# A change to a kernel

A Trainium2 kernel in Tile. Each change is traced through the code before it is run; then its result is given, and at the end why.

## The inputs

From the reference program:

~~~python
D_MODEL = 2048
BATCH = 1
SEQ = 256
DEPTH = 1
GRID_W = 64
CTX_LEN = 256
D_MIX = D_MODEL
HG_WIDTH = D_MIX // 2
HG_HEADS = 8
HG_DK = HG_WIDTH // HG_HEADS
HG_DV = HG_WIDTH // HG_HEADS
HG_CHUNK = 64
RG_WIDTH = D_MIX - HG_WIDTH
RG_BLOCKS = 8
RG_BW = RG_WIDTH // RG_BLOCKS
RG_CONV = 4
RG_C = 8.0
FFN_CONV = 3
D_FF = 11 * D_MODEL // 4
N_PROJ = 5 * HG_WIDTH + 2 * RG_WIDTH
EPS = 1e-6
kernel_name = "hybrid_hgrn2_rglru_dit_trunk"
_first_inputs = setup_inputs
_narrow_inputs = setup_inputs
~~~

The reference program's inputs, by name, type and shape:

~~~text
x: float32 [1, 256, 2048]
c: float32 [1, 2048]
ctx: float32 [1, 256, 2048]
c_ctx: float32 [2048]
w_mod: float32 [1, 2048, 12288]
b_mod: float32 [1, 12288]
norm_g: float32 [1, 4, 2048]
w_in: float32 [1, 2048, 7168]
hg_lower_bounds: float32 [1, 2, 1024]
hg_norm_g: float32 [1, 1024]
rg_conv_w: float32 [1, 4, 1024]
rg_conv_b: float32 [1, 1024]
rg_wa: float32 [1, 2, 8, 128, 128]
rg_ba: float32 [1, 2, 1024]
rg_wx: float32 [1, 2, 8, 128, 128]
rg_bx: float32 [1, 2, 1024]
rg_lambda: float32 [1, 2, 1024]
w_out: float32 [1, 2048, 2048]
ffn_w_up: float32 [1, 2048, 11264]
ffn_conv_w: float32 [1, 3, 11264]
ffn_conv_b: float32 [1, 11264]
ffn_w_down: float32 [1, 5632, 2048]
~~~

## The kernel

This version passes the check below. Parts that the changes do not touch are left out, as marked.

~~~python
from contextlib import ExitStack
import numpy as np
import concourse.bass as bass
import concourse.tile as tile
from concourse import mybir
from concourse._compat import with_exitstack
F32 = mybir.dt.float32
F32R = mybir.dt.float32r
U8 = mybir.dt.uint8
AF = mybir.ActivationFunctionType
OP = mybir.AluOpType
PSUM = bass.MemoryType.PSUM
D = 2048
KC = D // 128
T = 256
NH = 8
DFF = 11 * D // 4
NJ = DFF // 128
GW = 64
GR = T // GW
EPS = 1e-6
_SM = {}
# ... lines 23 to 27 left out
SMALL = _off
EARLY = [("rx", 0), ("rx", 1), ("rx", 2), ("zf", 0), ("zb", 0), ("v", 0)]
ORDER = [("q", 0), ("zf", 1), ("zb", 1), ("rx", 3), ("v", 1), ("q", 1),
# ... lines 31 to 37 left out
BASE = {"q": 0, "zf": 8, "zb": 16, "v": 24, "g": 32, "rx": 40, "rg": 48}
# ... lines 39 to 57 left out
):
    nc = tc.nc
    ctx.enter_context(tc.manual_schedule())
    pe, act, dve, pool = nc.tensor, nc.scalar, nc.vector, nc.gpsimd
    def sub(t, off, dims):
        return bass.AP(tensor=t.tensor, offset=t.offset + off, ap=[list(t.ap[0])] + dims)
    cp = ctx.enter_context(tc.tile_pool(name="cp", bufs=1))
    wp = ctx.enter_context(tc.tile_pool(name="wp", bufs=1))
    mp = ctx.enter_context(tc.tile_pool(name="mp", bufs=2))
    psm = ctx.enter_context(tc.tile_pool(name="psm", bufs=3, space=PSUM))
    psl = ctx.enter_context(tc.tile_pool(name="psl", bufs=2, space=PSUM))
    pss = ctx.enter_context(tc.tile_pool(name="pss", bufs=1, space=PSUM))
    psx = ctx.enter_context(tc.tile_pool(name="psx", bufs=1, space=PSUM))
    def mbank():
        return psm.tile([128, 512], F32, name="mb", tag="mb")
    def lbank():
        return psl.tile([128, 512], F32, name="lv", tag="lv")
    turn = {"s": 0}
    def sbank(which=None):
        if which is None:
            which = turn["s"] = 1 - turn["s"]
        return pss.tile([128, 512], F32, name="sd", tag=f"sd{which}")
    def xbank():
        return psx.tile([128, 512], F32, name="xb", tag="xb")
    sm = cp.tile([128, SMALL], F32, name="sm")
    nc.sync.dma_start(sm, small)
    def P(name, k=0, n=1):
        o = _SM[name] + k
        return sm[:, o:o + n]
    ident = cp.tile([128, 128], F32, name="ident")
    masks = cp.tile([128, 7, 128], U8, name="masks")
    sel = cp.tile([4, 2], F32, name="sel")
    ones = cp.tile([128, 1], F32, name="ones")
    dve.memset(ones, 1.0)
    entries = []
    gens = []
    halves = []
    fetched, ring = {}, {}
    state = {"next": 0, "split": 0, "fetch": 0}
    H = 1024
    LATER = object()
    BACK = ("rg_all", "mod2_all", "mod2_sum", "norms", "mix_gen", "transposes", "gate2", "second_norm", "gate_rows",
            "first_norm")
    RING = 3
    DEPTH = 4
    LEAD = 2
    def add_entry(**e):
        e["half0"] = len(halves)
        e["nh"] = e.get("nh", 2)
        halves.extend((len(entries), h) for h in range(e["nh"]))
        entries.append(e)
    def fetch(upto=None):
        while state["fetch"] < (upto or len(entries)):
            j = state["fetch"]
            if j >= RING:
                e = entries[j - RING]
                if state["next"] <= j - RING if e["nh"] == 0 else state["split"] < e["half0"] + e["nh"]:
                    return
            fetched[j] = wp.tile([128, D], F32, name="wf", tag="wf", bufs=RING)
            n = entries[j]["nh"] * H or D
            nc.sync.dma_start(fetched[j][:, :n], entries[j]["src"])
            state["fetch"] += 1
    def split_to(k, lo=dve):
        while state["split"] <= min(k, len(halves) - 1):
            j, h = halves[state["split"]]
            if j not in fetched or (entries[state["next"]]["nh"] == 0 and j > state["next"] + 1):
                return
            wh = wp.tile([128, H], F32R, name="wh", tag="wh", bufs=DEPTH)
            wl = wp.tile([128, H], F32R, name="wl", tag="wl", bufs=DEPTH)
            w = fetched[j][:, h * H:(h + 1) * H]
            if entries[j].get("hi") == "dve":
                dve.tensor_copy(wh, w)
            else:
                act.activation(wh, w, AF.Copy)
            lo.tensor_tensor(wl, w, wh.bitcast(F32), op=OP.subtract)
            ring[state["split"]] = (wh, wl)
            state["split"] += 1
            fetch()
    def step(which=None):
        later = []
        for g in which or list(gens):
            try:
                if next(g) is LATER:
                    later.append(g)
            except StopIteration:
                gens.remove(g)
        for g in later:
            try:
                next(g)
            except StopIteration:
                gens.remove(g)
    def alive(*names):
        return [g for g in gens if g.__name__ in names]
    def drain():
        while gens:
            step()
    def run(upto):
        while state["next"] < upto:
            i = state["next"]
            e = entries[i]
            for name in e.get("after", ()):
                while alive(name):
                    step(alive(name))
            for c in range(e["nt"]):
                split_to(e["half0"] + c * e["nh"] // e["nt"] + LEAD)
                if "pre" in e:
                    e["pre"](c)
                step()
                e["mm"](c, (lambda h: ring[e["half0"] + h]) if e["nh"] else fetched[i])
            if e.get("done"):
                e["done"]()
            state["next"] += 1
            fetch()
    def run_group(n):
        i = state["next"]
        ps = [entries[i + b]["view"]() for b in range(n)]
        for kc in range(KC):
            for b in range(n):
                k = entries[i + b]["half0"]
                entries[i + b]["mmk"](ps[b], kc, lambda h: ring[k + h], kc)
        for b in range(n):
            entries[i + b]["done"]()
        state["next"] += n
    def tasks_after(gen):
        gens.insert(sum(g.__name__ not in BACK for g in gens), gen)
    def add_s1(src, h, n, after, view=None, hi="act", order=range(KC)):
        box = {}
        nt = n // 128
        per = KC // nt
        def start():
            box["ps"] = mbank()[:, :n] if view is None else view()
            return box["ps"]
        def mmk(ps, kc, get, i):
            wh, wl = get(kc // 8)
            w = slice(kc % 8 * 128, (kc % 8 + 1) * 128)
            hh, hl = h["hh"][:, kc, :n], h["hl"][:, kc, :n]
            pe.matmul(ps, wh[:, w], hh, start=(i == 0), stop=False)
            pe.matmul(ps, wh[:, w], hl, start=False, stop=False)
            pe.matmul(ps, wl[:, w], hh, start=False, stop=(i == KC - 1))
        def mm(c, get):
            if c == 0:
                start()
            for i in range(c * per, (c + 1) * per):
                mmk(box["ps"], order[i], get, i)
        def done():
            g = after(box["ps"])
            if g is not None:
                tasks_after(g)
        add_entry(src=src, nt=nt, mm=mm, mmk=mmk, view=start, done=done, hi=hi)
    pre = ExitStack()
    hp = tc.tile_pool(name="hp", bufs=1, side="right")
    hpool = hp.__enter__()
    h1 = {"hh": hpool.tile([128, KC, 512], F32R, name="hh"), "hl": hpool.tile([128, KC, 512], F32R, name="hl")}
    lp_ = tc.tile_pool(name="oyp", bufs=1)
    oyp = lp_.__enter__()
    oy = oyp.tile([128, KC, T], F32, name="oy")
    ot, yt = oy[:, :NH, :], oy[:, NH:, :]
    tp = pre.enter_context(tc.tile_pool(name="tp", bufs=1))
    xt = [oy.rearrange("p (k a) t -> p k (a t)", a=2), tp.tile([128, KC // 2, 512], F32, name="xt")]
    def xk(kc, n=1):
        h, k = divmod(kc, KC // 2)
        return xt[h][:, k:k + n, :] if n > 1 else xt[h][:, k, :]
    mod1 = {}
    def add_mod1(g, q, after, whole):
        rows = 2 if whole else 4
        def mm(c, get):
            if q == 0:
                mod1["ps"] = sbank(g // 4)
            ps = mod1["ps"][0:rows, :]
            for k in range(4):
                if whole:
                    pe.matmul(ps, cs[:, :, 4 * q + k], get[:, k * 512:(k + 1) * 512],
                              start=(q == 0 and k == 0), stop=(q == 3 and k == 3))
                    continue
                wh, wl = get(k // 2)
                cc = c4[:, 4 * q + k, :]
                s = slice(k % 2 * 512, (k % 2 + 1) * 512)
                pe.matmul(ps, cc, wh[:, s], start=(q == 0 and k == 0), stop=False)
                pe.matmul(ps, cc, wl[:, s], start=False, stop=(q == 3 and k == 3))
        def done():
            if q == 3:
                tasks_after(after(mod1["ps"], sel if rows == 4 else ident[0:2, 0:2]))
        add_entry(src=wmod[g, q], nt=1, nh=0 if whole else 2, mm=mm, done=done)
    s1 = cp.tile([128, 2, KC], F32, name="s1")
    sh1 = cp.tile([128, 2, KC], F32, name="sh1")
    def mod1_sums(ps, sel):
        n = sel.shape[0]
        sb = tp.tile([4, 512], F32, name="msb", tag="msb", bufs=2)[0:n, :]
        act.activation(sb, ps[0:n, :], AF.Copy)
        yield
        if n == 4:
            yield
        for j in range(4):
            pe.matmul(ps[:, 2 * j:2 * j + 2], sb[:, j * 128:(j + 1) * 128], sel, start=True, stop=True)
        yield
        return ps[:, 0:8].rearrange("p (j w) -> p w j", w=2)
    def mod1_shift(g):
        def gen(ps, sel):
            v = yield from mod1_sums(ps, sel)
            b = P("bm", 4 * g, 4)[:, None, :].to_broadcast([128, 2, 4])
            dve.tensor_tensor(sh1[:, :, 4 * g:4 * g + 4], v, b, op=OP.add)
        return gen
    def mod1_scale(g):
        def h1_gen(ps, sel):
# ... lines 262 to 267 left out
            if g:
                yield
            while not xdone:
                yield
            for kc in range(4 * g, 4 * g + 4):
                f = tp.tile([128, 512], F32, name="hf", tag="hf", bufs=2)
                for w in range(2):
                    t = slice(w * 256, (w + 1) * 256)
                    act.activation(h1["hh"][:, kc, t], xk(kc)[:, t], AF.Identity,
                                   bias=sh1[:, w, kc:kc + 1], scale=s1[:, w, kc:kc + 1])
                    (pool if 0 < g < 3 else dve).tensor_scalar(
                        f[:, t], xk(kc)[:, t], s1[:, w, kc:kc + 1], sh1[:, w, kc:kc + 1], op0=OP.mult, op1=OP.add)
                dve.tensor_tensor(h1["hl"][:, kc, :], f, h1["hh"][:, kc, :].bitcast(F32), op=OP.subtract)
                if kc % 2:
                    yield
# ... lines 283 to 285 left out
    def add_early(g, third):
        def mm(c, get):
            wh, wl = get(0)
            b = 2 * third + c
            if g == 0:
                early[b] = (mbank, mbank, mbank, lbank, lbank, xbank)[b]()
            for k in range(4):
                kc = 4 * g + k
                w = slice(c * 512 + k * 128, c * 512 + (k + 1) * 128)
                pe.matmul(early[b], wh[:, w], h1["hh"][:, kc, :], start=(kc == 0), stop=False)
                pe.matmul(early[b], wh[:, w], h1["hl"][:, kc, :], start=False, stop=False)
                pe.matmul(early[b], wl[:, w], h1["hh"][:, kc, :], start=False, stop=(kc == KC - 1))
        def done():
            if g == 3:
                for b in range(2 * third, 2 * third + 2):
                    name, i = EARLY[b]
                    tasks_after(rx_raw(i, early[b]) if name == "rx" else raw(name, early[b]))
        add_entry(src=wearly[g, third], nt=2, nh=1, mm=mm, done=done, after=("h1_gen",))
    due = iter((15, 17, 19, 23, 25, 27, 29, 31, 32, 32, 32, 32))
    todo = [(g, third) for g in range(4) for third in range(3)]
    n = next(due)
    for i in range(32):
        g, q = divmod(i, 4)
        g, kind = divmod(g, 2)
        add_mod1(4 * kind + g, q, (mod1_shift, mod1_scale)[kind](g), i < 16)
        while todo and n == i + 1:
            add_early(*todo.pop(0))
            n = next(due, None)
    n_start = len(entries)
    afters = {
        "rx": lambda b, ps: rx_raw(b, ps), "rg": lambda b, ps: rgate_gen(b, ps), "zf": lambda h, ps: z_gen(h, 0, ps),
        "zb": lambda h, ps: z_gen(h, 1, ps), "v": lambda h, ps: v_gen(h, ps), "q": lambda h, ps: q_gen(h, ps),
        "g": lambda h, ps: g_gen(h, ps)}
    for i, (name, b) in enumerate(ORDER):
        add_s1(win[i], h1, 512 if name in ("rx", "zf", "zb", "v") else 256,
               lambda ps, name=name, b=b: afters[name](b, ps), hi="dve" if name == "rg" else "act")
    n_close = len(entries) - 2
    n_g = len(entries)
    mix = {}
    last = [0, 1, 2, 3, 4, 5, 8, 9, 10, 11, 12, 13, 14, 15, 6, 7]
    for n in range(KC):
        add_s1(wout[n], mix, 256, lambda ps, n=n: out_gen(n, ps), order=last if n == 0 else range(KC))
    n_out = len(entries)
    h2 = {}
    upbox = {}
    def up_view(j, half):
        def f():
            upbox[j, half] = (mbank, lbank)[half]()[:, :T + 2]
            return upbox[j, half]
        return f
    for j in range(NJ):
        add_s1(wup[j], h2, T + 2, lambda ps: None, view=up_view(j, 0))
        add_s1(wup[NJ + j], h2, T + 2, lambda ps, j=j: up_gen(j), view=up_view(j, 1))
    n_up = len(entries)
    dn = {}
    def down_mm(half, kc, tb, wh, wl, ns=(0, 1)):
        ah, al = dn[half * NJ + kc]
        t = slice(tb * 128, (tb + 1) * 128)
        for a, w, first, last in ((ah, wh, True, False), (ah, wl, False, False), (al, wh, False, True)):
            for n in ns:
                s = slice(n * 512, (n + 1) * 512)
                pe.matmul(dn["ps" + str(half)][tb * 2 + n], a[:, t], w[:, s],
                          start=(kc == 0 and first), stop=(kc == NJ - 1 and last))
    def add_down(half, u):
        def mm(c, get):
            kc = 2 * u + c
            if u == 0 and c == 0:
                dn["ps" + str(half)] = [lbank(), lbank(), sbank(), sbank()] if half == 0 else \
                    [xbank(), mbank(), mbank(), mbank()]
            last = u >= NJ // 2 - 2 and half == 1
            if not last:
                for tb in range(2):
                    down_mm(half, kc, tb, *get(c))
                dn.pop(half * NJ + kc)
            elif u == NJ // 2 - 2:
                dn["w", c] = get(c)
            else:
                for ns in (((0, 1),), ((0,), (1,)))[c]:
                    for k in range(4):
                        down_mm(half, NJ - 4 + k, c, *(dn["w", k] if k < 2 else get(k - 2)), ns)
                    for n in ns:
                        final(c, n)
        def pre(c):
            k = half * NJ + 2 * u + c + 2
            if k < 2 * NJ:
                act_split(k)
        def done():
            if u == NJ // 2 - 1:
                if half == 0:
                    tasks_after(down_gen())
        add_entry(src=wdn[half, u], nt=2, mm=mm, done=done, pre=pre)
    for half in range(2):
        for u in range(NJ // 2):
            add_down(half, u)
    nc.sync.dma_start(sel, sel_d)
    fetch()
    def load_x(q):
        nc.sync.dma_start(xk(4 * q, 4), xs[:, 4 * q:4 * q + 4, :])
    load_x(0)
    nc.sync.dma_start(ident, ident_d)
    mf32 = tp.tile([128, 7 * 128], F32, name="mf32")
    cs = cp.tile([128, 2, KC], F32, name="cs")
    c4 = cp.tile([128, KC, 4], F32R, name="c4")
    sg = tp.tile([128, 32], F32, name="csg")
# ... lines 390 to 395 left out
    lb = cp.tile([128, 2 * NH], F32, name="lb")
    oml = cp.tile([128, 2 * NH], F32, name="oml")
    sp4, sp8 = P("c", 0, 16), P("c", 16, 16)
    def gate_consts():
        ss_ = tp.tile([128, 16], F32, name="lbs")
        se = tp.tile([128, 16], F32, name="lbe")
        sr = tp.tile([128, 16], F32, name="lbr")
        la = tp.tile([128, 16], F32, name="la")
        lu = tp.tile([128, 16], F32, name="lu")
        lz = tp.tile([128, 16], F32, name="lz")
        lp = tp.tile([128, 16], F32, name="lp")
# ... lines 407 to 433 left out
    dummy = cp.tile([128, 1], F32, name="dummy")
    def sqrt_table():
        act.activation(dummy, ones, AF.Sqrt)
    def rsqrt(dst, src, scale, t1, t2):
        dve.tensor_scalar(t1, src, scale, EPS, op0=OP.mult, op1=OP.add)
        act.activation(t2, t1, AF.Sqrt)
        dve.reciprocal(dst, t2)
        dve.tensor_tensor(t2, dst, dst, op=OP.mult)
        dve.scalar_tensor_tensor(t2, t2, -0.5, t1, op0=OP.mult, op1=OP.mult)
        dve.scalar_tensor_tensor(dst, t2, 1.5, dst, op0=OP.add, op1=OP.mult)
    rq = cp.tile([128, 3, 16], F32, name="rq")
    def token_sums(sqs, nb, bank=sbank):
        ps = bank()
        for b in range(nb):
            for i, sq in enumerate(sqs):
                pe.matmul(ps[:, b:b + 1], sq[:, b * 128:(b + 1) * 128], ones,
                          start=(i == 0), stop=(i == len(sqs) - 1))
        return ps[:, :nb]
    def spread(cols, nb, bank=sbank):
        ps = bank()
        for b in range(nb):
            pe.matmul(ps[:, b * 128:(b + 1) * 128], cols[:, b:b + 1].to_broadcast([128, 128]), ident,
                      start=True, stop=True)
        return ps[:, :nb * 128]
    xdone = []
    def first_norm():
        qs = tp.tile([128, 2, 512], F32, name="qs0")
        for q in range(4):
            if q < 3:
                load_x(q + 1)
            for i in range(4 * q, 4 * q + 4, 2):
                sq = tp.tile([128, 2, 512], F32, name="sq", tag="sq", bufs=2)
# ... lines 466 to 482 left out
        rb0 = tp.tile([128, 512], F32, name="rb0")
        act.activation(rb0, pb, AF.Copy)
        for kc in range(KC):
# ... lines 486 to 490 left out
    def raw(name, ps):
        o = {"zf": 0, "zb": 512, "v": 1024}[name]
        act.activation(oyf[:, o:o + 512], ps, AF.Copy)
        raws[name] = oyf[:, o:o + 512]
        return
        yield
    fdone = set()
    def rx_raw(b, ps):
        if b < 7:
            o = {0: 8, 1: 6, 2: 14, 3: 12, 4: 6, 5: 14, 6: 6}[b] * T
            t = oyf[:, o:o + 512]
        else:
            while NH - 1 not in fdone:
                yield
            t = hq.tile([128, 2, 512], F32, name="f", tag="f", bufs=1)[:, 0, :]
        act.activation(raster(t[:, :T]), colmaj(ps[:, :T]), AF.Copy)
        act.activation(t[:, T:], ps[:, T:], AF.Copy)
        rgsrc[b] = t
    def raster(t):
        return t.rearrange("p (r w) -> p w r", r=GR)
    def colmaj(t):
        return t.rearrange("p (w r) -> p w r", r=GR)
# ... lines 513 to 517 left out
    gg1 = cp.tile([128, KC], F32, name="gg1")
    s2 = cp.tile([128, KC], F32, name="s2")
    sh2 = cp.tile([128, KC], F32, name="sh2")
    mod2 = {}
    def mod2_fetch(u):
        g, kc = divmod(u, KC)
        if 8 + g < 24 and u not in mod2:
            mod2[u] = mp.tile([128, 512], F32, name="wm", tag="wm", bufs=5)
            nc.sync.dma_start(mod2[u], wmod[8 + g, kc // 4][:, (kc % 4) * 512:(kc % 4 + 1) * 512])
    def mod2_acc(g, acc):
        for kc in range(KC):
            u = KC * g + kc
            for ahead in range(5):
                mod2_fetch(u + ahead)
            w = mod2.pop(u)
            cc = cs[:, 0, kc:kc + 1]
            if kc == 0:
                dve.tensor_scalar(acc, w, cc, None, op0=OP.mult)
            else:
                dve.scalar_tensor_tensor(acc, w, cc, acc, op0=OP.mult, op1=OP.add)
            yield
    def mod2_gen():
        for g in range(12):
            acc = mp.tile([128, 512], F32, name="macc", tag="macc", bufs=2)
            yield from mod2_acc(g, acc)
            gens.append(mod2_sum(g, acc))
# ... lines 544 to 547 left out
        ps = xbank()
# ... lines 549 to 574 left out
    ssq = cp.tile([128, 2 * NH], F32, name="ssq")
    hp2_cm = tc.tile_pool(name="hp2", bufs=1, side="right")
    hq = hp2_cm.__enter__()
    pc = hq.tile([128, 2, T], F32, name="pc")
    pool.memset(pc, 1.0)
    wgs = {}
    def wg_fetch(b):
        if b < NH:
            wgs[b] = hq.tile([128, 4, 128], F32, name="wg", tag="wg")
            nc.sync.dma_start(wgs[b], wgate[b])
    ydone = set()
    def rg_all():
        for b in range(NH):
            while b not in rgsrc:
                yield
            yield from rg_chain(b, rgsrc[b].rearrange("p (a t) -> p a t", a=2))
            ydone.add(b)
    def rg_chain(b, x):
        xh, xl, wh, wl = (hq.tile([128, 512], F32R, name=n, tag=n) for n in ("xh", "xl", "gh", "gl"))
        wg = wgs[b].rearrange("p a n -> p (a n)")
        act.activation(wh, wg, AF.Copy)
        pool.tensor_tensor(wl, wg, wh.bitcast(F32), op=OP.subtract)
        wg_fetch(b + 1)
        xc = hq.tile([128, 2, T], F32, name="xc", tag="xc")
# ... lines 599 to 609 left out
        for d in range(2):
            k = 8 * d + b
            r, iv, th, t = (hq.tile([128, 512], F32, name=n, tag=n) for n in ("r", "iv", "th", "t"))
# ... lines 613 to 641 left out
    def rgate_gen(b, ps):
        while b not in ydone:
            yield
        gl = cp.tile([128, T], F32, name="gl", tag="gl", bufs=1)
        act.activation(raster(gl), colmaj(ps), AF.Gelu_apprx_tanh)
        yield
        pool.tensor_tensor(yt[:, b, :], yt[:, b, :], gl, op=OP.mult)
# ... lines 649 to 652 left out
    def z_gen(h, d, ps):
        if d == 0:
            hd[h] = {"f": hq.tile([128, 2, 512], F32, name="f", tag="f", bufs=1) if h else
                     oyf[:, :1024].rearrange("p (a t) -> p a t", a=2),
                     "k": hq.tile([128, 2, 512], F32, name="k", tag="k", bufs=2)}
        f, k = hd[h]["f"], hd[h]["k"]
        act.activation(k[:, d, :], ps, AF.Sigmoid, scale=-1.0)
        act.activation(f[:, d, :], ps, AF.Sigmoid)
        yield
        o, l = oml[:, 8 * d + h:8 * d + h + 1], lb[:, 8 * d + h:8 * d + h + 1]
        dve.tensor_scalar(f[:, d, :], f[:, d, :], o, l, op0=OP.mult, op1=OP.add)
        dve.tensor_scalar(k[:, d, :], k[:, d, :], o, None, op0=OP.mult)
    def v_gen(h, ps):
        if h:
            vt = hq.tile([128, 512], F32, name="vt", tag="vt")
# ... lines 668 to 674 left out
        v = hq.tile([128, 4, 128], F32, name="v", tag="v", bufs=2)
# ... lines 676 to 680 left out
    def q_gen(h, ps):
        while h and h - 1 in hd:
            yield
        q = hq.tile([128, T], F32, name="q", tag="q")
        act.activation(q, ps, AF.Sigmoid)
        yield
        dve.tensor_tensor(q, q, ps, op=OP.mult)
        yield from tree(h, q)
    def tree(h, q):
        f, k, v = hd[h]["f"], hd[h]["k"], hd[h]["v"]
        qa = hq.tile([128, 2, T], F32, name="qa", tag="qa")
        ks = hq.tile([128, T], F32, name="ks", tag="kc", bufs=3)
        ad = hq.tile([128, 2, 128], F32, name="ad", tag="ad")
# ... lines 694 to 706 left out
        kc, qc = {}, {}
        def join(i):
            dve.copy_predicated(ad, masks[:, i:i + 1, :].to_broadcast([128, 2, 128]), levs.pop(i))
        levs = {}
        for i in range(10):
            hh = 1 << i
            n = T // (2 * hh)
            if 1 < i < 9:
# ... lines 715 to 717 left out
                for b in range(2):
                    s = slice(b * 128, (b + 1) * 128)
                    pe.matmul(bank[:, o + b * 128:o + (b + 1) * 128], kc[i - 2][:, s], qc[i - 2][:, s],
                              start=True, stop=True)
                levs[i - 2] = bank[:, o:o + T].rearrange("p (a b) -> p a b", a=2)
                if i == 2:
                    first = bank[:, 0:T]
            if i == 3:
                act.activation(ad.rearrange("p a b -> p (a b)"), first, AF.Copy)
            elif i % 2 and i > 3:
                join(i - 4)
                join(i - 3)
            if i < 7:
                kv = sub(k, 0, [[2 * hh, n], [512 + hh, 2], [1, hh]])
                qv = sub(qa, hh, [[2 * hh, n], [T - hh, 2], [1, hh]])
                kc[i] = hq.tile([128, T], F32, name="kc", tag="kc", bufs=3)
                qc[i] = hq.tile([128, T], F32, name="qc", tag="qc", bufs=3)
                for dst, src in ((kc[i], kv), (qc[i], sub(qa, T, [[2 * hh, n], [hh - T, 2], [1, hh]]))):
                    act.activation(dst.rearrange("p (n a i) -> p n a i", a=2, i=hh), src, AF.Copy)
                yield LATER
                if i == 3:
                    join(0)
                pool.tensor_tensor(kv, kv, sub(tt, 1, [[2, n], [ts - 1, 2], [0, hh]]), op=OP.mult)
                dve.tensor_tensor(qv, qv, sub(tt, 0, [[2, n], [ts + 1, 2], [0, hh]]), op=OP.mult)
                tn = hq.tile([128, 2, n], F32, name=f"tn{i}", tag=f"tn{i % 2}")
                dve.tensor_tensor(tn, sub(tt, 0, [[ts, 2], [2, n]]), sub(tt, 1, [[ts, 2], [2, n]]), op=OP.mult)
                tt, ts = tn, n
                fdone.add(h)
            if i == 9:
                lev2 = lbank()
                pe.matmul(lev2[:, 0:128], k[:, 0, 0:128], qa[:, 0, 128:T], start=True, stop=True)
                pe.matmul(lev2[:, 128:T], k[:, 1, 128:T], qa[:, 1, 0:128], start=True, stop=True)
            yield
        ax = q.rearrange("p (a b) -> p a b", a=2)
# ... lines 752 to 754 left out
        yield
        pcx = lbank()
        for s in range(2):
            for d in range(2):
                pe.matmul(pcx[:, s * T:(s + 1) * T], k[:, d, T + s * 128:T + (s + 1) * 128], qa[:, d, :],
                          start=(d == 0), stop=(d == 1))
        ac = qa
        act.activation(ac.rearrange("p a b -> p (a b)"), pcx, AF.Copy)
        yield
        po = lbank()[:, :T]
        for b in range(2):
            t = slice(b * 128, (b + 1) * 128)
            for i, (vi, m) in enumerate(((2, ac[:, 0, t]), (3, ac[:, 1, t]), (b, ad[:, b, :]), (1 - b, ax[:, 1 - b, :]))):
                pe.matmul(po[:, t], v[:, vi, :], m, start=(i == 0), stop=(i == 3))
        act.activation(ot[:, h, :], po, AF.Copy)
        sq = qa[:, 0, :]
        act.activation(sq, po, AF.Square)
        yield
        pq = lbank()
        for b in range(2):
            pe.matmul(pq[:, b:b + 1], sq[:, b * 128:(b + 1) * 128], ones, start=True, stop=True)
        dve.tensor_copy(ssq[:, 2 * h:2 * h + 2], pq[:, 0:2])
        del hd[h]
        hdone.add(h)
    def head_norm(h0, n):
        s = slice(2 * h0, 2 * (h0 + n))
        rsqrt(rso[:, s], ssq[:, s], 1.0 / 128, rq[:, 0, s], rq[:, 1, s])
    rso = cp.tile([128, 2 * NH], F32, name="rso")
    def g_gen(h, ps):
        sg = cp.tile([128, T], F32, name="gl", tag="gl", bufs=1)
        act.activation(sg, ps, AF.Silu)
        while h not in normed:
            yield
        dve.scalar_tensor_tensor(ot[:, h, :], ot[:, h, :], P("hg", h), sg, op0=OP.mult, op1=OP.mult)
        pb = spread(rso[:, 2 * h:2 * h + 2], 2)
        dve.tensor_tensor(ot[:, h, :], ot[:, h, :], pb, op=OP.mult)
    normed, hdone = set(), set()
    def norms():
        while NH - 2 not in hdone:
            yield
        yield
        head_norm(0, NH - 1)
        normed.update(range(NH - 1))
        while NH - 1 not in hdone:
            yield
        yield
        head_norm(NH - 1, 1)
        normed.add(NH - 1)
    gens.append(norms())
    run(n_close)
    while alive("q_gen", "norms", "rg_all", "rgate_gen", "rx_raw"):
        step()
    hp2_cm.__exit__(None, None, None)
    mix_cm = tc.tile_pool(name="mixp", bufs=1)
    mixp = mix_cm.__enter__()
    mix["hh"] = mixp.tile([128, KC, T], F32R, name="mh")
    mix["hl"] = mixp.tile([128, KC, T], F32R, name="ml")
    def mix_split(k):
        a, b = (raster, colmaj) if k < NH else ((lambda x: x), (lambda x: x))
        hi, lo, v = a(mix["hh"][:, k, :]), a(mix["hl"][:, k, :]), b(oy[:, k, :])
        act.activation(hi, v, AF.Copy)
        (pool if k % 3 == 1 else dve).tensor_tensor(lo, v, hi.bitcast(F32), op=OP.subtract)
    def mix_gen():
        for k in (0, 1, 2, 3, 4, 5, 8, 9, 10, 11, 12, 13, 14, 15):
            mix_split(k)
            if k % 4 == 3:
                yield
    gens.append(mix_gen())
    run(n_g)
    while alive("g_gen", "mix_gen"):
        step()
    mix_split(6)
    mix_split(7)
    hp.__exit__(None, None, None)
    def transposes():
        for tb in range(2):
            for q in range(4):
                pt = sbank()
                for j in range(4):
                    pe.transpose(pt[:, j * 128:(j + 1) * 128], x1[:, 4 * q + j, tb * 128:(tb + 1) * 128], ident)
                act.activation(x1t[:, tb, q * 512:(q + 1) * 512], pt, AF.Copy)
                yield
    def act_split(k):
        kc = k % NJ
        ah, al = (ap_.tile([128, T], F32R, name=n, tag=n, bufs=4) for n in ("ah", "al"))
        act.activation(ah, actt[:, kc, :], AF.Copy)
        dve.tensor_tensor(al, actt[:, kc, :], ah.bitcast(F32), op=OP.subtract)
        dn[k] = (ah, al)
    def up_gen(j):
        while not normed2:
            yield
        t = upp.tile([128, 2, T], F32, name="ut", tag="ut", bufs=2)
        u = mp.tile([128, 512], F32, name="macc", tag="macc", bufs=2).rearrange("p (w t) -> p w t", w=2)
        b = upp.tile([128, 2, 2], F32, name="ub", tag="ub", bufs=2)
        for w in range(2):
            ch = w * NJ + j
            p = upbox.pop((j, w))
            dve.tensor_tensor(u[:, w, :], p[:, :T], rb2, op=OP.mult)
            dve.tensor_scalar(b[:, w, 0:1], p[:, T:T + 1], -1.0, None, op0=OP.mult)
            dve.scalar_tensor_tensor(b[:, w, 1:2], b[:, w, 0:1], fws[:, ch:ch + 1], P("fb", ch), op0=OP.mult, op1=OP.add)
            act.activation(t[:, w, :], u[:, w, :], AF.Identity, bias=b[:, w, 1:2], scale=P("fw", 2 * NJ + ch))
        yield
        for w in range(2):
            ch = w * NJ + j
            dve.scalar_tensor_tensor(t[:, w, 1:], u[:, w, :T - 1], P("fw", ch), t[:, w, 1:], op0=OP.mult, op1=OP.add)
            dve.scalar_tensor_tensor(t[:, w, :T - 1], u[:, w, 1:], P("fw", 4 * NJ + ch), t[:, w, :T - 1],
                                     op0=OP.mult, op1=OP.add)
            e = t[:, w, 0::T - 1]
            w02 = sub(sm, _SM["fw"] + ch, [[4 * NJ, 2]])
            dve.scalar_tensor_tensor(e, w02, b[:, w, 0:1], e, op0=OP.mult, op1=OP.add)
        yield
        act.activation(t[:, 0, :], t[:, 0, :], AF.Gelu_apprx_tanh)
        pool.tensor_tensor(actt[:, j, :], t[:, 0, :], t[:, 1, :], op=OP.mult)
    xq = ctx.enter_context(tc.tile_pool(name="xq", bufs=1, side="right"))
    h2_cm = tc.tile_pool(name="h2p", bufs=1, side="right")
    h2p = h2_cm.__enter__()
    x1 = xq.tile([128, KC, T], F32, name="x1")
    nc.sync.dma_start(x1, xr)
    op_cm = tc.tile_pool(name="op", bufs=1, side="right")
    opp = op_cm.__enter__()
    mg = oy
    sacc = opp.tile([128, T], F32, name="sacc")
    sqs = {}
    def out_gen(n, ps):
        sqs[n] = opp.tile([128, T], F32, name="sqm", tag="sqm", bufs=2) if n else sacc
        act.activation(sqs[n], ps, AF.Square)
        if 0 < n < KC - 1:
            pool.tensor_tensor(sacc, sacc, sqs[n], op=OP.add)
        if n < KC - 1:
            act.activation(mg[:, n, :], ps, AF.Identity, scale=gg1[:, n:n + 1])
        else:
            sqs["last"] = ps
        return
        yield
    run(n_out - 1)
    fws = masks.rearrange("p l t -> p (l t)").bitcast(F32)[:, :2 * NJ]
    pool.tensor_tensor(fws, P("fw", 0, 2 * NJ), P("fw", 2 * NJ, 2 * NJ), op=OP.add)
    pool.tensor_tensor(fws, fws, P("fw", 4 * NJ, 2 * NJ), op=OP.add)
    pool.tensor_scalar(fws, fws, -1.0, None, op0=OP.mult)
    h2["hh"] = h2p.tile([128, KC, T + 2], F32R, name="h2h")
    h2["hl"] = h2p.tile([128, KC, T + 2], F32R, name="h2l")
    v = sh2[:, :, None].to_broadcast([128, KC, 2])
    act.activation(h2["hh"][:, :, T:], v, AF.Copy)
    dve.tensor_tensor(h2["hl"][:, :, T:], v, h2["hh"][:, :, T:].bitcast(F32), op=OP.subtract)
    run(n_out)
    split_to(entries[n_out + 2]["half0"] - 2)
    sqrt_table()
    drain()
    rb = opp.tile([128, T], F32, name="rb2")
    c = rq[:, :, 0:2]
    rsqrt(c[:, 0, :], token_sums([sacc, sqs[KC - 1]], 2), 1.0 / D, c[:, 1, :], c[:, 2, :])
    pb = spread(c[:, 0, :], 2)
    def residual(eng, ks, r=rb):
        s = slice(ks[0], ks[-1] + 1)
        eng.tensor_tensor(mg[:, s, :], mg[:, s, :], r[:, None, :].to_broadcast([128, len(ks), T]), op=OP.mult)
        eng.tensor_tensor(x1[:, s, :], x1[:, s, :], mg[:, s, :], op=OP.add)
    def scaled(ks):
        for n in ks:
            act.activation(h2["hh"][:, n, :T], x1[:, n, :], AF.Identity, scale=s2[:, n:n + 1])
            dve.scalar_tensor_tensor(h2["hl"][:, n, :T], x1[:, n, :], s2[:, n:n + 1],
                                     h2["hh"][:, n, :T].bitcast(F32), op0=OP.mult, op1=OP.subtract)
    residual(dve, range(0, 1), pb)
    act.activation(rb, pb, AF.Copy)
    residual(pool, range(10, 13))
    residual(dve, range(1, 2))
    scaled(range(0, 1))
    act.activation(mg[:, KC - 1, :], sqs["last"], AF.Identity, scale=gg1[:, KC - 1:])
    residual(dve, range(2, 3))
    scaled(range(1, 2))
    residual(dve, range(3, 5))
    scaled(range(2, 3))
    split_to(entries[n_out + 2]["half0"] - 1, lo=pool)
    residual(pool, range(13, 16))
    residual(dve, range(5, 7))
    scaled(range(3, 5))
    residual(dve, range(7, 10))
    scaled(range(5, 16))
    for ks in (range(0, 4), range(4, 8), range(8, 12), range(12, 16)):
        s = slice(ks[0], ks[-1] + 1)
        act.activation(mg[:, s, :], x1[:, s, :], AF.Square)
        if ks[0]:
            pool.tensor_tensor(mg[:, 0:4, :], mg[:, 0:4, :], mg[:, s, :], op=OP.add)
        if ks[0] == 4:
            split_to(entries[n_out + 2]["half0"] + 0)
    qs = mp.tile([128, 512], F32, name="macc", tag="macc", bufs=2)
    pool.tensor_tensor(qs, mg[:, 0:2, :].rearrange("p k t -> p (k t)"), mg[:, 2:4, :].rearrange("p k t -> p (k t)"),
                       op=OP.add)
    normed2 = []
    def second_norm():
        yield
        yield
        yield
        c = rq[:, :, 2:4]
        rsqrt(c[:, 0, :], token_sums([qs[:, :T], qs[:, T:]], 2), 1.0 / D, c[:, 1, :], c[:, 2, :])
        yield
        act.activation(rb2, spread(c[:, 0, :], 2), AF.Copy)
        normed2.append(1)
    gens.append(second_norm())
    run_group(2)
    rb2 = cp.tile([128, T], F32, name="gl", tag="gl", bufs=1)
    op_cm.__exit__(None, None, None)
    mix_cm.__exit__(None, None, None)
    lp_.__exit__(None, None, None)
    ap_ = ctx.enter_context(tc.tile_pool(name="ap", bufs=1, reuse_waits="tile"))
    x1t = ap_.tile([128, 2, D], F32, name="x1t")
    actt = ap_.tile([128, NJ, T], F32, name="actt")
    x1f = x1.rearrange("p k t -> p (k t)")
    gacc = x1f[:, :D]
    up_cm = tc.tile_pool(name="upp", bufs=1, reuse_waits="tile")
    upp = up_cm.__enter__()
    run(n_out + 4)
    gens.append(transposes())
    run(n_out + 12)
    def gate2():
        due = 0.0
        for g in range(4):
            for _ in mod2_acc(12 + g, gacc[:, g * 512:(g + 1) * 512]):
                due += 2.0
                while due >= 1:
                    due -= 1
                    yield
    gens.append(gate2())
    run(n_up - 2)
    act_split(0)
    act_split(1)
    run(n_up)
    drain()
    up_cm.__exit__(None, None, None)
    h2_cm.__exit__(None, None, None)
    dp = ctx.enter_context(tc.tile_pool(name="dp", bufs=1, reuse_waits="tile"))
    gt = dp.tile([128, D], F32, name="gt")
    yg = dp.tile([128, 2, D], F32, name="yg")
    gr = yg[:, 1, :]
    st, base = rso[:, 0:8], rso[:, 8:10]
    def gate_rows():
        nc.sync.dma_start(gt, rows[0:1, :].to_broadcast([128, D]))
        nc.sync.dma_start(gr, rows[1:2, :].to_broadcast([128, D]))
        yield
        for n in range(4):
            s = slice(n * 512, (n + 1) * 512)
            ps = mbank()
            pe.matmul(ps, ones.to_broadcast([128, 128]), gacc[:, s], start=True, stop=True)
            dve.tensor_tensor(gt[:, s], ps, gt[:, s], op=OP.add)
            dve.scalar_tensor_tensor(gt[:, s], gt[:, s], -0.5, gr[:, s], op0=OP.mult, op1=OP.mult)
            yield
    def square(half, tb, n):
        sq = dp.tile([128, 512], F32, name="sqd", tag="sqd", bufs=2)
        k = tb * 4 + half * 2 + n
        act.activation(sq, dn["ps" + str(half)][tb * 2 + n], AF.Square, accum_out=st[:, k:k + 1])
    def gated(half, tb, n):
        s = slice(half * 1024 + n * 512, half * 1024 + (n + 1) * 512)
        dve.tensor_tensor(yg[:, tb, s], dn["ps" + str(half)][tb * 2 + n], gt[:, s], op=OP.mult)
    def down_gen():
        for i in range(4):
            gated(0, *divmod(i, 2))
            yield
            square(0, *divmod(i, 2))
        yield
        for tb in range(2):
            a = base[:, tb:tb + 1]
            dve.tensor_scalar(a, st[:, 4 * tb:4 * tb + 1], 1.0 / D, EPS, op0=OP.mult, op1=OP.add)
            dve.scalar_tensor_tensor(a, st[:, 4 * tb + 1:4 * tb + 2], 1.0 / D, a, op0=OP.mult, op1=OP.add)
    def final(tb, n):
        k = slice(4 + tb, 5 + tb)
        t, r, e, a = rq[:, 0, k], rq[:, 1, k], rq[:, 2, k], base[:, tb:tb + 1]
        if n == 0:
# ... lines 1021 to 1031 left out
        for n in (3, 0, 1, 2):
            s = slice(n * 512, (n + 1) * 512)
            if n == 3:
                act.activation(yg[:, tb, s], yg[:, tb, s], AF.Identity, scale=r)
                pool.tensor_tensor(yg[:, tb, s], yg[:, tb, s], x1t[:, tb, s], op=OP.add)
            else:
                dve.scalar_tensor_tensor(yg[:, tb, s], yg[:, tb, s], r, x1t[:, tb, s],
                                         op0=OP.mult, op1=OP.add)
        for n in (0, 1, 2, 3):
            s = slice(n * 512, (n + 1) * 512)
            (nc.sync, act)[n % 2 * tb].dma_start(out[tb * 128:(tb + 1) * 128, s], yg[:, tb, s])
    sqrt_table()
    gens.append(gate_rows())
    run(len(entries))
    drain()
def _cols(a):
    a = np.asarray(a)
    return a.reshape(-1, 128).T
def _blocks(w):
    k, n = w.shape
    return w.reshape(k // 128, 128, n // 128, 128).transpose(2, 1, 0, 3).reshape(n // 128, 128, k)
def _layout(i):
    x = i["x"][0]
    cm = x.reshape(GR, GW, D).transpose(1, 0, 2).reshape(T, D)
    tok = np.concatenate([cm, i["ctx"][0]], axis=0)
    chan = lambda a: a.reshape(a.shape[0], KC, 128).transpose(2, 1, 0)
    small = np.concatenate([
        _cols(i["c"]), _cols(i["c_ctx"]), _cols(i["norm_g"]), _cols(i["b_mod"]), _cols(i["hg_lower_bounds"]),
# ... lines 1060 to 1079 left out
_INS = ["small", "xs", "xr", "rows", "wmod", "wearly", "win", "wout", "wup", "wdn", "wgate", "ident", "masks", "sel"]
def kernel(**inputs):
# ... lines 1082 to 1088 left out
    for name in _INS:
        a = np.ascontiguousarray(laid[name])
        arrays[f"in_{name}_dram"] = a
        args.append(nc.dram_tensor(f"in_{name}_dram", a.shape, _mybir.dt.from_np(a.dtype), kind="ExternalInput").ap())
    args.append(nc.dram_tensor("out_0_dram", (T, D), _mybir.dt.float32, kind="ExternalOutput").ap())
# ... lines 1094 to 1098 left out
~~~

## The check

Each version is built for the chip and then run in the instruction-level simulator with its race detector on. The run must end, and the outputs must be finite and agree with the reference within bounds. A version can fail by a data race, a semaphore race, a deadlock, NaN or inf, wrong values, a read of memory that it has not written, or a refusal by the build. The simulator fills memory that was never written with NaN and refuses most reads of bytes that still belong to an earlier tile. Tile gives a tile its slot at its first write; tiles of one tag take their slots in the order in which the code first writes them, while other ready work may be reordered; a deadlock over slots is found when the kernel is built.

## Change 1, to the kernel above

~~~diff
--- before.py
+++ after.py
@@ -101,6 +101,7 @@
     RING = 3
     DEPTH = 4
     LEAD = 2
+    more = {"halves": ()}
     def add_entry(**e):
         e["half0"] = len(halves)
         e["nh"] = e.get("nh", 2)
@@ -122,8 +123,9 @@
             j, h = halves[state["split"]]
             if j not in fetched or (entries[state["next"]]["nh"] == 0 and j > state["next"] + 1):
                 return
-            wh = wp.tile([128, H], F32R, name="wh", tag="wh", bufs=DEPTH)
-            wl = wp.tile([128, H], F32R, name="wl", tag="wl", bufs=DEPTH)
+            pool_, d = (more["wp"], 4) if state["split"] in more["halves"] else (wp, DEPTH)
+            wh = pool_.tile([128, H], F32R, name="wh", tag="wh", bufs=d)
+            wl = pool_.tile([128, H], F32R, name="wl", tag="wl", bufs=d)
             w = fetched[j][:, h * H:(h + 1) * H]
             if entries[j].get("hi") == "dve":
                 dve.tensor_copy(wh, w)
@@ -159,7 +161,7 @@
                 while alive(name):
                     step(alive(name))
             for c in range(e["nt"]):
-                split_to(e["half0"] + c * e["nh"] // e["nt"] + LEAD)
+                split_to(e["half0"] + c * e["nh"] // e["nt"] + e.get("lead", (LEAD, LEAD))[c % 2])
                 if "pre" in e:
                     e["pre"](c)
                 step()
@@ -168,15 +170,16 @@
                 e["done"]()
             state["next"] += 1
             fetch()
-    def run_group(n):
-        i = state["next"]
-        ps = [entries[i + b]["view"]() for b in range(n)]
+    def run_group(n, between):
+        es = entries[state["next"]:state["next"] + n]
+        ps = [e["view"]() for e in es]
         for kc in range(KC):
-            for b in range(n):
-                k = entries[i + b]["half0"]
-                entries[i + b]["mmk"](ps[b], kc, lambda h: ring[k + h], kc)
-        for b in range(n):
-            entries[i + b]["done"]()
+            between(kc)
+            for a, b in ((0, 0), (1, 0), (0, 1)):
+                for p, e in zip(ps, es):
+                    e["mmp"](p, kc, a, b, ring[e["half0"] + kc // 8][a], kc == 0 and a + b == 0, kc == KC - 1 and b == 1)
+        for e in es:
+            e["done"]()
         state["next"] += n
     def tasks_after(gen):
         gens.insert(sum(g.__name__ not in BACK for g in gens), gen)
@@ -194,6 +197,8 @@
             pe.matmul(ps, wh[:, w], hh, start=(i == 0), stop=False)
             pe.matmul(ps, wh[:, w], hl, start=False, stop=False)
             pe.matmul(ps, wl[:, w], hh, start=False, stop=(i == KC - 1))
+        def mmp(ps, kc, a, b, w, first, last):
+            pe.matmul(ps, w[:, kc % 8 * 128:(kc % 8 + 1) * 128], h[("hh", "hl")[b]][:, kc, :n], start=first, stop=last)
         def mm(c, get):
             if c == 0:
                 start()
@@ -203,7 +208,7 @@
             g = after(box["ps"])
             if g is not None:
                 tasks_after(g)
-        add_entry(src=src, nt=nt, mm=mm, mmk=mmk, view=start, done=done, hi=hi)
+        add_entry(src=src, nt=nt, mm=mm, mmp=mmp, view=start, done=done, hi=hi)
     pre = ExitStack()
     hp = tc.tile_pool(name="hp", bufs=1, side="right")
     hpool = hp.__enter__()
@@ -330,13 +335,16 @@
     upbox = {}
     def up_view(j, half):
         def f():
-            upbox[j, half] = (mbank, lbank)[half]()[:, :T + 2]
+            upbox[j, half] = (mbank, xbank if j == 2 else lbank)[half]()[:, :T + 2]
             return upbox[j, half]
         return f
     for j in range(NJ):
         add_s1(wup[j], h2, T + 2, lambda ps: None, view=up_view(j, 0))
         add_s1(wup[NJ + j], h2, T + 2, lambda ps, j=j: up_gen(j), view=up_view(j, 1))
     n_up = len(entries)
+    for i, lead in enumerate(((3, 3), (3, 3), (4, 5), (6, 7))):
+        entries[n_out - 4 + i]["lead"] = lead
+    GROUP = 4
     dn = {}
     def down_mm(half, kc, tb, wh, wl, ns=(0, 1)):
         ah, al = dn[half * NJ + kc]
@@ -841,7 +849,7 @@
         dve.tensor_tensor(al, actt[:, kc, :], ah.bitcast(F32), op=OP.subtract)
         dn[k] = (ah, al)
     def up_gen(j):
-        while not normed2:
+        while not normed2 or j > 1 and j - 2 not in updone:
             yield
         t = upp.tile([128, 2, T], F32, name="ut", tag="ut", bufs=2)
         u = mp.tile([128, 512], F32, name="macc", tag="macc", bufs=2).rearrange("p (w t) -> p w t", w=2)
@@ -865,6 +873,7 @@
         yield
         act.activation(t[:, 0, :], t[:, 0, :], AF.Gelu_apprx_tanh)
         pool.tensor_tensor(actt[:, j, :], t[:, 0, :], t[:, 1, :], op=OP.mult)
+        updone.add(j)
     xq = ctx.enter_context(tc.tile_pool(name="xq", bufs=1, side="right"))
     h2_cm = tc.tile_pool(name="h2p", bufs=1, side="right")
     h2p = h2_cm.__enter__()
@@ -872,6 +881,8 @@
     nc.sync.dma_start(x1, xr)
     op_cm = tc.tile_pool(name="op", bufs=1, side="right")
     opp = op_cm.__enter__()
+    more["wp"] = opp
+    more["halves"] = [entries[n_out]["half0"] + i for i in (0, 1, 3, 5)]
     mg = oy
     sacc = opp.tile([128, T], F32, name="sacc")
     sqs = {}
@@ -897,10 +908,9 @@
     act.activation(h2["hh"][:, :, T:], v, AF.Copy)
     dve.tensor_tensor(h2["hl"][:, :, T:], v, h2["hh"][:, :, T:].bitcast(F32), op=OP.subtract)
     run(n_out)
-    split_to(entries[n_out + 2]["half0"] - 2)
     sqrt_table()
     drain()
-    rb = opp.tile([128, T], F32, name="rb2")
+    rb = sacc
     c = rq[:, :, 0:2]
     rsqrt(c[:, 0, :], token_sums([sacc, sqs[KC - 1]], 2), 1.0 / D, c[:, 1, :], c[:, 2, :])
     pb = spread(c[:, 0, :], 2)
@@ -915,42 +925,42 @@
                                      h2["hh"][:, n, :T].bitcast(F32), op0=OP.mult, op1=OP.subtract)
     residual(dve, range(0, 1), pb)
     act.activation(rb, pb, AF.Copy)
-    residual(pool, range(10, 13))
     residual(dve, range(1, 2))
-    scaled(range(0, 1))
+    scaled(range(0, 2))
     act.activation(mg[:, KC - 1, :], sqs["last"], AF.Identity, scale=gg1[:, KC - 1:])
-    residual(dve, range(2, 3))
-    scaled(range(1, 2))
-    residual(dve, range(3, 5))
-    scaled(range(2, 3))
-    split_to(entries[n_out + 2]["half0"] - 1, lo=pool)
-    residual(pool, range(13, 16))
-    residual(dve, range(5, 7))
-    scaled(range(3, 5))
-    residual(dve, range(7, 10))
-    scaled(range(5, 16))
-    for ks in (range(0, 4), range(4, 8), range(8, 12), range(12, 16)):
-        s = slice(ks[0], ks[-1] + 1)
-        act.activation(mg[:, s, :], x1[:, s, :], AF.Square)
-        if ks[0]:
-            pool.tensor_tensor(mg[:, 0:4, :], mg[:, 0:4, :], mg[:, s, :], op=OP.add)
-        if ks[0] == 4:
-            split_to(entries[n_out + 2]["half0"] + 0)
-    qs = mp.tile([128, 512], F32, name="macc", tag="macc", bufs=2)
-    pool.tensor_tensor(qs, mg[:, 0:2, :].rearrange("p k t -> p (k t)"), mg[:, 2:4, :].rearrange("p k t -> p (k t)"),
-                       op=OP.add)
-    normed2 = []
+    residual(dve, range(2, 4))
+    residual(dve, range(4, 6))
+    scaled(range(2, 6))
+    split_to(entries[n_out + GROUP]["half0"] - 1)
+    residual(dve, range(6, 9))
+    scaled(range(6, 9))
+    def between(kc):
+        if kc == 2:
+            residual(dve, range(9, 12))
+            scaled(range(9, 12))
+        if kc == 5:
+            residual(dve, range(12, 16))
+            scaled(range(12, 16))
+        if kc in (8, 10):
+            split_to(entries[n_out + GROUP]["half0"] + (kc - 8) // 2)
+        if kc >= 12:
+            s = slice(4 * (kc - 12), 4 * (kc - 11))
+            act.activation(mg[:, s, :], x1[:, s, :], AF.Square)
+            if kc > 12:
+                dve.tensor_tensor(mg[:, 0:4, :], mg[:, 0:4, :], mg[:, s, :], op=OP.add)
+    normed2, updone = [], set()
     def second_norm():
-        yield
-        yield
         yield
         c = rq[:, :, 2:4]
         rsqrt(c[:, 0, :], token_sums([qs[:, :T], qs[:, T:]], 2), 1.0 / D, c[:, 1, :], c[:, 2, :])
         yield
         act.activation(rb2, spread(c[:, 0, :], 2), AF.Copy)
         normed2.append(1)
+    run_group(GROUP, between)
+    qs = mp.tile([128, 512], F32, name="macc", tag="macc", bufs=2)
+    dve.tensor_tensor(qs, mg[:, 0:2, :].rearrange("p k t -> p (k t)"), mg[:, 2:4, :].rearrange("p k t -> p (k t)"),
+                      op=OP.add)
     gens.append(second_norm())
-    run_group(2)
     rb2 = cp.tile([128, T], F32, name="gl", tag="gl", bufs=1)
     op_cm.__exit__(None, None, None)
     mix_cm.__exit__(None, None, None)
@@ -962,7 +972,7 @@
     gacc = x1f[:, :D]
     up_cm = tc.tile_pool(name="upp", bufs=1, reuse_waits="tile")
     upp = up_cm.__enter__()
-    run(n_out + 4)
+    run(n_out + 6)
     gens.append(transposes())
     run(n_out + 12)
     def gate2():
~~~

### Trace

1. The hunks in diff order.
   - `more` is a new dict. `split_to` takes pool and depth from it, so tags `wh`/`wl` may also live in `opp` with 4 slots.
   - `run` uses a per-entry `lead` pair in place of `LEAD`.
   - `run_group(n, between)` covers four entries, with a new `mmp` and a new order of the three products.
   - `up_view` takes `xbank` for j = 2, half 1.
   - Leads (3,3), (3,3), (4,5), (6,7) go to entries n_out-4 to n_out-1; `GROUP = 4`.
   - `up_gen` gains a gate on `updone`.
   - `more["wp"] = opp`, with halves 0, 1, 3, 5 counted from n_out.
   - `rb = sacc` replaces a tile, and one `split_to` goes.
   - Residual, scaling and squares are regrouped, partly into `between`; `qs` moves to DVE after the group; `second_norm` loses two yields.
   - `run(n_out + 6)` replaces `run(n_out + 4)` before `transposes`.

2. Space. `opp` gains 8 tiles of 4096 B = 32768 and loses 1024. Outside `cp` the new peak is: `wp` 3·8192 + 8·4096 = 57344; `mp` 5·2048 + 2·2048 = 14336; `oy` 16384; `mixp` 32768; `x1` 16384; `h2p` 2·16·258·4 = 33024; `opp` 1024 + 2048 + 32768 = 35840. The sum is 206080 B. The unchanged head phase holds `wp` + `mp` 71680, `oy` 16384, `h1` 65536 and printed `hq` tiles: pc 2048, wg 2048, xh/xl/gh/gl 8192, xc 2048, r/iv/th/t 8192, f 4096, k 8192, vt 2048, v 4096, q 1024, qa 2048, kc 3072, ad 1024, qc 3072, tn0/tn1 1536, which is 52736. That totals 206336 B before hidden tiles, with the same `cp`. The new peak is 256 B below a layout already known to fit, so no overflow.

3. Slots of `wh` before the group (halves relative to n_out, one wp ring of 4). Entry n_out-4 has half0 -8: c=0 splits to -5 (slots -8..-5 live, -9 already multiplied); c=1 splits -4 into -8's slot after mm(c=0). Entry n_out-3: -3 replaces -7, then -2 replaces -6. Entry n_out-2, c=0: `split_to(-4+4)` does -1 (replaces -5) and 0 (opp). c=1: `-3+5` does 1 (opp) and 2 (wp, replaces -4, multiplied at c=0). Entry n_out-1, c=0: `-2+6` does 3 (opp) and 4 (replaces -3). c=1: `-1+7` does 5 (opp) and 6 (replaces -2, just multiplied). Later `split_to(entries[n_out + GROUP]["half0"] - 1)` does 7, replacing -1. Every displaced tile has its last matmul emitted earlier, so no slot cycle.

4. Could `split_to` return early, leaving `ring` without a key? Half 2 needs entry n_out+1 fetched, which needs entry n_out-2 split: -4 and -3 are done. Half 4 needs n_out-1 split, done with -1. Half 6 needs entry n_out split, done with 1. `fetch()` follows every split, so the keys exist.

5. Splits inside the group. wp now holds 2, 4, 6, 7. `between(8)` splits half 8 into the slot of 2, the first half of entry n_out+1; its last use is kc = 7, already emitted. `between(10)` splits 9 into the slot of 4, the first half of n_out+2, also finished. Next, entry n_out+4 with lead 2 splits 10 and 11 into the slots of 6 and 7, emitted in the group. Their fetch needs n_out+1 and n_out+2 split, which holds.

6. Group arithmetic. `mmp` gives (0,0) wh·hh, (1,0) wl·hh, (0,1) wh·hl: the same three products. `start` is true only at kc = 0 with a+b = 0; `stop` only at kc = 15 with b = 1. `ring[half0 + kc//8][a]` gives the proper tile, and `kc % 8 * 128` its column. Does interleaving four open groups clear bits across them? The Trainium skill on PSUM says a first matmul clears the whole 2 KiB bank it writes; the four views are two `mb` and two `lv` tiles, each a bank of its own.

7. Banks: mb 3, lv 2, sd0, sd1, xb = 8. up0 and up1 take mb slots of outputs 13 and 14; up2 takes output 15's, last read by `act.activation(mg[:, KC - 1, :], sqs["last"], ...)` before the group. Both lv slots stay held until `up_gen(0)` and `up_gen(1)` read them. j = 2 half 1 therefore goes to xb, whose mod2 users end in `drain()`; `mod2_sum` is partly hidden, but it is drained. The norm uses only sd0/sd1.

8. Does each kc have `h2` written before its matmul? Residuals: 0, 1, 2-3, 4-5, 6-8, then 9-11 at kc = 2 and 12-15 at kc = 5. `scaled`: 0-1, 2-5, 6-8, 9-11, 12-15. Matmul 9 follows the emission at kc = 2 and 12 that at kc = 5. All sixteen are covered once; columns T: are written earlier, before `run(n_out)`. `mg[:,15]` is written before residual 12-15. Squares at kc 12 to 15 cover blocks 0-3, 4-7, 8-11, 12-15 after all residuals, and the adds run at 13 to 15.

9. `rb = sacc`: `token_sums` reads `sacc` first, then `act.activation(rb, pb, AF.Copy)` overwrites it; residual 0 uses `pb` itself. The default `r=rb` binds to the live tile. The Tile dependence on the earlier matmul read orders the write.

10. Generators. After the group `gens` = up_gen0, up_gen1, second_norm. Entry n_out+4 c=0: both wait, the norm yields; c=1: token sums and rsqrt, yield. Entry n_out+5 c=0: spread, `rb2`, `normed2`. By then `rb2` is assigned and `upp`, `ap_` are open. c=1: up0 and up1 do part one, freeing their mb and lv banks, before entry n_out+6 asks for mb. At n_out+6 c=0 they do part two, and up2 waits on `updone`; at c=1 both finish and up2 starts in the same pass. Entry n_out+7 takes an lv slot already read.

11. Tag `macc`, 2 slots: qs A, u0 B, u1 A, u2 B. qs is read by the token sums before u1; u0 is read in part two before u2, which the `updone` gate guarantees. `ut` and `ub` follow likewise. `while not normed2 or j > 1 and j - 2 not in updone` parses as intended, and `updone` exists before the first step.

12. Is `x1` still read when `gacc` overwrites it? `transposes` needs eight steps to emit its eight groups; entries n_out+6 to n_out+11 give twelve, so all reads precede `gate2`.

13. `op_cm.__exit__` follows the group and `qs`, so all reads of the opp weights and `mg` are emitted. Later left pools may fall on old opp bytes. Does crossing sides bring an unguarded reuse? `mixp` already falls on old right-side `hp2` bytes and `dp` on `h2p` bytes, and Tile's tile releases depend on all accessors. The new case has the same form with earlier accessors.

14. Weighing. The riskiest new access is the split of half 8 into the slot of half 2 while the group is open; it closes because `between(kc)` runs at kc = 8, after the kc = 7 matmuls. Space is the other narrow point, closed by the 256 B comparison. No fault follows from the printed lines, so the forecast is a pass.

Verdict before the run: it passes the check (chance of passing: 88 in 100).

### Result

The version passed the check. It also gave the right result on a Trainium2 chip.

## Why change 1 passed

A near version deadlocked:

~~~text
DeadlockException: Deadlock detected!
Tile wf_8162 (needed by I-8163, InstDMACopy from kernel.py::119) is waiting for a slot of tag 'wf' (without tag= or offset=, a tile's tag is its name) of pool 'wp' (bufs=3); all of that tag's slots are held by wf_7850, wf_7978, wf_8052.
Tile sd_8210 (needed by I-8211, InstMatmult from kernel.py::842) is waiting for a slot of tag 'sd1' of pool 'pss' (bufs=1); all of that tag's slots are held by sd_8127.
Tile ut_8116 (needed by I-8122, InstActivation from kernel.py::863) is waiting for a slot of tag 'ut' (without tag= or offset=, a tile's tag is its name) of pool 'upp' (bufs=2); all of that tag's slots are held by ut_8054, ut_8065.
[cut]
~~~

From that version to this one:

~~~diff
--- before.py
+++ after.py
@@ -850,5 +850,5 @@
         dn[k] = (ah, al)
     def up_gen(j):
-        while not normed2:
+        while not normed2 or j > 1 and j - 2 not in updone:
             yield
         t = upp.tile([128, 2, T], F32, name="ut", tag="ut", bufs=2)
@@ -874,4 +874,5 @@
         act.activation(t[:, 0, :], t[:, 0, :], AF.Gelu_apprx_tanh)
         pool.tensor_tensor(actt[:, j, :], t[:, 0, :], t[:, 1, :], op=OP.mult)
+        updone.add(j)
     xq = ctx.enter_context(tc.tile_pool(name="xq", bufs=1, side="right"))
     h2_cm = tc.tile_pool(name="h2p", bufs=1, side="right")
@@ -948,5 +949,5 @@
             if kc > 12:
                 dve.tensor_tensor(mg[:, 0:4, :], mg[:, 0:4, :], mg[:, s, :], op=OP.add)
-    normed2 = []
+    normed2, updone = [], set()
     def second_norm():
         yield
~~~

The easiest place to break is tag `ut`: `bufs=2` in pool `upp`, read until the end of `up_gen` by `act.activation(t[:, 0, :], t[:, 0, :], AF.Gelu_apprx_tanh)` and the `pool.tensor_tensor` after it. In change 1 `up_gen(0)` and `up_gen(1)` start together at entry n_out+5, c=1; `up_gen(2)` joins after that entry.

Without the gate, at n_out+6, c=0, the first two do part two and `up_gen(2)` emits its first `act.activation(t[:, w, :], u[:, w, :], AF.Identity, ...)` in the same pass, before `up_gen(0)`'s Gelu. `tc.manual_schedule()` makes ScalarE issue its instructions in the order written, and the Gelu that must run before the slot is freed sits behind the waiting instruction. The message fits: `ut_8116`, needed by the InstActivation I-8122, waits while `ut_8054` and `ut_8065` hold both slots. The `wf` and `sd1` waits are likely consequences, since split copies and evacuations of `pt` also run on ScalarE.

`while not normed2 or j > 1 and j - 2 not in updone`, with `updone.add(j)` after the last use, delays `up_gen(2)` to c=1, after both Gelus. Before change 1, the norm ended at entry n_out+4, c=0, so `up_gen(0)` and `up_gen(1)` finished at n_out+5, c=1, before `up_gen(2)` was added. The rule comes from the code (two slots, emission order under `tc.manual_schedule()`) and the message.

The trace in hindsight. The forecast was right. Step 10 decided it: it traced `up_gen(2)` waiting at n_out+6, c=0, and starting at c=1 after both finish.

Step 11 holds but is loose twice. "which the `updone` gate guarantees", said of u0, is true, but the gate is not needed there: `up_gen(0)` emits part two earlier in the same pass even without the gate, so the order of `gens` secures `macc`. "`ut` and `ub` follow likewise": `ub` is last read in part two, but `ut` in part three, so only `ut` needs the gate. The trace thus never named the ScalarE cycle that the gate breaks.

Step 2 rested on a comparison; the build settles that the space fits.

To carry over. Under `tc.manual_schedule()`, when a change lets several generators that share a two-slot tag start closer together, find the last reader of each tile and check that it is emitted before the third tile's first write, above all when both run on the same engine.
